# A change to a kernel

A Trainium2 kernel in raw Bass. Each change is traced through the code before it is run; then its result is given, and at the end why.

## The inputs

From the reference program:

~~~python
D_MODEL = 1024
BATCH = 1
SEQ = 256
DEPTH = 1
RWKV_HEADS = 8
RWKV_HD = 64
RWKV_W = RWKV_HEADS * RWKV_HD
DECAY_LORA = 64
ICLR_LORA = 64
VRES_LORA = 32
GATE_LORA = 128
LNX_EPS = 64e-5
SB_HEADS = 8
SB_HD = 64
SB_W = SB_HEADS * SB_HD
SB_BLOCK = 128
MEM_LEN = 256
MEM_HEADS = 4
MEM_HD = 128
MEM_W = MEM_HEADS * MEM_HD
N_BRANCH = 3
BRANCH_W = 512
D_FF = 2816
CONV_W = 3
NORM_EPS = 1e-6
RWKV_SPLITS = (RWKV_W, RWKV_W, RWKV_W, DECAY_LORA, ICLR_LORA, GATE_LORA)
RWKV_COLS = sum(RWKV_SPLITS)
IN_COLS = RWKV_COLS + 3 * SB_W + MEM_W + N_BRANCH * D_MODEL
D_MIX = D_MODEL
ATTN_HEADS = 8
ATTN_HD = 64
ATTN_W = ATTN_HEADS * ATTN_HD
MOBA_BLOCK = 256
MOBA_TOPK = 3
Q_BLOCK = 128
REC_HEADS = 4
REC_DK = 128
REC_DV = 128
REC_W = REC_HEADS * REC_DK
REC_VW = REC_HEADS * REC_DV
REC_CHUNK = 64
PEER_HEADS = 8
PEER_NKEYS = 128
PEER_N = PEER_NKEYS * PEER_NKEYS
PEER_DKEY = 256
PEER_TOPK = 16
PEER_TOKEN_BLOCK = 128
IN_COLS_2 = sum(IN_WIDTHS)
_drawn_inputs = setup_inputs
def setup_inputs(seed=0):
    out = dict(first_inputs(seed))
    for name, value in second_inputs(seed + 1).items():
        if name != "x":
            out[name + "_2"] = value
    return out
def setup_inputs(seed=0):
    import zlib
    import numpy as np
    out = dict(_drawn_inputs(seed))
    spreads = {}
    factors = {'decay_w2': 6.478,
     'iclr_a0': 4.214,
     'k_k': 29.915,
     'k_a': 2.948,
     'lnx_g': 13.854,
     'lnx_b': 30.951,
     'sb_q_norm_g': 18.298,
     'sb_k_norm_g': 15.928,
     'mem_norm_g': 8.0,
     'mem_q_norm_g': 8.0,
     'mem_k_norm_g': 8.0,
     'conv_b': 11.8,
     'rec_lb_logits_2': 3.026,
     'rec_norm_g_2': 46.088,
     'norm2_g_2': 47.09,
     'norm2_g': 4.732,
     'norm1_g_2': 2.788}
    for name, (base, spread) in spreads.items():
        noise = np.random.default_rng([zlib.crc32(name.encode()), seed]).standard_normal(out[name].shape)
        drawn = base * np.exp(spread * noise) if base else spread * noise
        out[name] = __import__('jax').numpy.asarray(drawn.astype(out[name].dtype))
    for name, factor in factors.items():
        out[name] = (out[name] * factor).astype(out[name].dtype)
    return out
~~~

## The kernel

This version passes the check below. Parts that the changes do not touch are left out, as marked.

~~~python
import numpy as np
import concourse.bass as bass
from concourse import mybir
F32 = mybir.dt.float32
U32 = mybir.dt.uint32
F32R = mybir.dt.float32r
ALU = mybir.AluOpType
ACT = mybir.ActivationFunctionType
AX = mybir.AxisListType
P = 128
T = 256
D = 1024
KT = D // P
# ... lines 14 to 22 left out
SLOTS = 4
PAGE = 8 * P
BIG = 3.0e38
DECAY_SCALE = -float(np.exp(-0.5))
N_IN_A, N_SBV, N_MK, N_MV, N_GATE = 26, 4, 4, 4, 24
N_BR, N_OUT, N_UP, N_DOWN = 12, 8, 2 * FT, FT
N_IN2, N_TV, N_QK, N_TI, N_G2, N_OUT2, N_WQ = 8, 4, 8, 4, 4, 8, 16
STAGES = ["in_a", "sbv", "mk", "mv", "gate0", "gate1", "br0", "gate2", "br2", "br1", "out", "up", "down", "in2", "tv", "qk", "ti", "g2", "out2", "wq"]
COUNTS = [N_IN_A, N_SBV, N_MK, N_MV, 8, 8, 4, 8, 4, 4, N_OUT, N_UP, N_DOWN, N_IN2, N_TV, N_QK, N_TI, N_G2, N_OUT2, N_WQ]
PAGE0 = {s: sum(COUNTS[:i]) for i, s in enumerate(STAGES)}
N_PAGES = sum(COUNTS)
SPLIT0 = PAGE0["gate2"] + 2
LATE0, N_LATE = PAGE0["wq"] + SLOTS + 1, N_WQ - SLOTS - 1
# ... lines 36 to 42 stand in the diff
TILE0 = {s: sum(TILES[x] for x in TILED[:i]) for i, s in enumerate(TILED)}
OUT_SEM = {"gate0": ("gate_out", 0), "gate1": ("gate_out", 8), "gate2": ("gate_out", 16),
           "br0": ("branch_out", 0), "br2": ("branch_out", 8), "br1": ("branch_out", 16)}
# ... lines 46 to 51 stand in the diff
        ("lnx_g", 4), ("lnx_b", 4), ("sb_q_g", 1), ("sb_k_g", 1), ("mem_g", 8), ("mem_q_g", 1), ("mem_k_g", 1),
        ("norm2_g", 8), ("conv_w0", 2 * FT), ("conv_w1", 2 * FT), ("conv_w2", 2 * FT), ("conv_b", 2 * FT),
        ("norm1_g_2", 8), ("lb0", 4), ("lb1", 4), ("rec_g", 4), ("norm2_g_2", 8)]
VCOL = {n: sum(c for _, c in VECS[:i]) for i, (n, _) in enumerate(VECS)}
N_VEC = sum(c for _, c in VECS)
# ... lines 57 to 68 left out
def numbered(names):
    return {n: i + 1 for i, n in enumerate(names.split())}
B_PE = numbered("lora_up gate_up kk_sum kk_spread bonus_up vtok near bktok pp0 pairs0 dd0 pairs1 dt0 pairs2 pp1 pairs3 dd1 pairs4 "
                "dt1 pairs5 pp2 pairs6 dd2 pairs7 dt2 pp3 dd3 dt3 pp32 dd32 pp64 dd64 g0 u0 y0 state g1 u1 y1 gn_mean qk_sum "
                "gn_var sbq_spread gn_spread mk_spread z0 z1 cum0 cum1 sbo score mem_flip mem_out")
# ... lines 74 to 80 stand in the diff
H_ACT = {n: i + 1 for i, n in enumerate(["sig", "log", "q", "far", "hn_sq", "hn_root", "gate"])}
H_DVE = {n: i + 1 for i, n in enumerate(["f", "k", "placed", "copied", "hn_mean", "hn_inv"])}
H_PE = {n: i + 1 for i, n in enumerate(["out", "hn_sum", "hn_spread"])}
# ... lines 84 to 108 left out
def build(nc, A):
    sems = {}
    def S(name):
        if name not in sems:
            sems[name] = nc.semaphore(name).__enter__()
        return sems[name]
# ... lines 115 to 117 left out
    vec = sb("vec", [P, N_VEC])
    ring_space = nc.sbuf_tensor("ring_lo", [P, SLOTS, PAGE], F32R)
    ring_lo = ring_space.__enter__()[:, :, :]
    ring_space.__exit__(None, None, None)
    ring = sb("ring", [P, SLOTS, PAGE])
    x = sb("x_res", [P, KT, T])
    hn = sb("h_norm", [P, KT, T])
# ... lines 125 to 129 left out
        def at(off, *shape):
            n = int(np.prod(shape))
            assert off + n <= size, (name, off, n)
            v = whole[:, off:off + n]
            if len(shape) == 2:
                v = v.rearrange("p (a b) -> p a b", b=shape[1])
            if len(shape) == 3:
                v = v.rearrange("p (a b c) -> p a b c", b=shape[1], c=shape[2])
            if len(shape) == 4:
                v = v.rearrange("p (a b c d) -> p a b c d", b=shape[1], c=shape[2], d=shape[3])
            return v
        return space, at
    space1, at = room("arena_mix", ARENA)
# ... lines 143 to 151 left out
    def V(name, i=0):
        return vec[:, VCOL[name] + i:VCOL[name] + i + 1]
    memn = at(0, KT, T)
    proj = at(2048, N_IN_A, T)
# ... lines 156 to 160 left out
    W0 = 20992
    raw_r, raw_k, raw_v = proj[:, 0:4, :], proj[:, 4:8, :], proj[:, 8:12, :]
    tmp1, tmp2, tmp3 = at(W0, 4, T), at(W0 + 1024, 4, T), at(W0 + 2048, 4, T)
    logw, iclr, cc, kk = (at(W0 + 3072 + 1024 * i, 4, T) for i in range(4))
    bT, kT, bonus, gT = (at(W0 + 7168 + 1024 * i, 4, T) for i in range(4))
    AR = at(W0 + 11264, 4, 2, 2, P)
    Vtok = at(W0 + 13312, 2, 512)
    Btok, Ktok = at(W0 + 14336, 512), at(W0 + 14848, 512)
    S1 = at(W0 + 15360, 4, 64)
    fac = at(W0 + 15616, 4, 1)
    mid = at(W0 + 15620, 8)
    lora_w = at(W0 + 15640, 2, 512)
    Y = at(W0 + 16664, 4, T)
    rk_rk = Y
# ... lines 175 to 180 stand in the diff
    Cn, Mn = at(W0 + 6144, ITEMS, NEAR), at(W0 + 6656, ITEMS, NEAR)
    DTn, DDn, PPn = at(W0 + 17688, ITEMS, NEAR), at(W0 + 18712, ITEMS, NEAR), at(W0 + 19224, ITEMS, NEAR)
    D64, PP64 = at(17920, ITEMS, 64), at(18944, ITEMS, 64)
    norm_at = [(at(13824, KT, T), at(19968, T), at(20224, T)), (at(11776, KT, T), at(20480, T), at(20736, T))]
    xg = at(15872, KT, T)
    mem_raw = at(17920, KT, T)
    zc = 3 * P
    sbz, sba = at(W0, 8, zc), at(W0 + 3072, 8, zc)
    sq_of = {"sbq": at(2048, 4, T), "sbk": at(3072, 4, T), "mq": at(4096, 4, T), "mk": at(17920, 4, T)}
    Y_sq = at(18944, 4, T)
    att_z, att_p, att_t = ([at(W0 + 8192 + 2048 * n + 512 * h, 2, T) for h in range(MH)] for n in range(3))
    att_m, att_s, att_r = (at(W0 + 19736 + 8 * n, MH, 2) for n in range(3))
    merged = at(W0 + 14336, KT, T)
    space1.__exit__(None, None, None)
    def typed(start, name, tiles):
        under, space = nc.sbuf_tensor("under_" + name, [P, start], F32), nc.sbuf_tensor(name, [P, tiles, T], F32R)
        under.__enter__()
        ap = space.__enter__()[:, :, :]
        space.__exit__(None, None, None)
        under.__exit__(None, None, None)
        return ap
# ... lines 202 to 207 stand in the diff
    merged_hi, merged_lo = typed(W0 + 6144, "merged_hi", KT), typed(W0 + 14336, "merged_lo", KT)
    late_space = nc.sbuf_tensor("late", [P, 2 * SLOTS + 4, PAGE], F32)
    late = late_space.__enter__()[:, :, :]
    late_space.__exit__(None, None, None)
    normf, y_junk = late[:, N_LATE - SLOTS, :], ring[:, 1, :]
# ... lines 213 to 218 stand in the diff
    HU, UU = 3, 6
    up_u = at2(768, UU, T)
# ... lines 221 to 226 left out
    _, at3 = room("arena_block2", ARENA - 2 * SLOTS * PAGE - 2 * KT * T)
# ... lines 228 to 258 left out
    UVS = 8
# ... lines 260 to 265 left out
    def bank_free(eng, tile):
        if tile >= SLOTS:
            sem, i = OWNER[tile - SLOTS]
            eng.wait_ge(S(sem), i + 1)
    def bank_of(stage, i):
        return bank[(TILE0[stage] + i) % SLOTS]
# ... lines 272 to 276 left out
        def step(ins):
            n[0] += 1
            done(eng, ins, name, n[0])
# ... lines 280 to 282 left out
    def _(sp):
        def load(slot, page, n):
            sp.dma_start(ring[:, slot, :], page).then_inc(S(f"page_in{slot}"), 16)
# ... lines 286 to 289 left out
        for s in range(2, SLOTS):
            load(s, A["pages"][s], 1)
# ... lines 292 to 298 stand in the diff
            load(page % SLOTS, A["pages"][page], 1)
            if PAGE0["out2"] <= page < PAGE0["out2"] + SLOTS:
                load_late(page - PAGE0["out2"])
        for page in range(PAGE0["wq"] - SLOTS, PAGE0["wq"]):
            sp.wait_ge(S("page_done"), page + 1)
            load_late(SLOTS + page % SLOTS)
            if page % SLOTS < SLOTS - 1:
                load_late(2 * SLOTS + page % SLOTS)
            else:
                sp.dma_start(normf, A["normf"]).then_inc(S("normf_in"), 16)
        sp.wait_ge(S("page_done"), PAGE0["wq"] + 1)
# ... lines 310 to 316 left out
    def _(pe):
        mm = nc.tensor.matmul
        def page_ready(page):
            if page in NTH:
                pe.wait_ge(S("lo_ready"), NTH[page])
            elif page >= LATE0:
                pe.wait_ge(S("late_in"), 16 * N_LATE)
            else:
                pe.wait_ge(S(f"page_in{page % SLOTS}"), 16 * (page // SLOTS + 1))
        def products(page, hi, lo):
# ... lines 327 to 334 stand in the diff
            first, n = part or (0, TILES[stage])
            for b in range(first, first + n):
                page = PAGE0[stage] + b
                page_ready(page)
                bank_free(pe, TILE0[stage] + b)
                out, ways = bank_of(stage, b), products(page, hi, lo)
                for tt in range(2 if by_token else 1):
                    for k in range(KT):
                        if ready and b == 0:
                            pe.wait_ge(S(ready[0]), ready[1] + k + 1)
                        for n_, (w, y) in enumerate(ways):
                            w, y = w[:, k * P:(k + 1) * P], y[:, k, :]
                            flags = dict(start=k == 0 and n_ == 0, stop=k == KT - 1 and n_ == len(ways) - 1)
                            if by_token:
                                last = mm(out[:, tt * P:(tt + 1) * P], y[:, tt * P:(tt + 1) * P], w, **flags)
                            else:
                                last = mm(out[:, 0:T], w, y, **flags)
                        if between:
                            between(k)
                last.then_inc(S("page_done"), 1)
        def first_pages(n, stage, hi, lo, ready, late_from):
            for k0, k1 in ((0, late_from), (late_from, KT)):
                for b in range(n):
# ... lines 358 to 368 left out
                    if k1 == KT:
                        last.then_inc(S("page_done"), 1)
        def down():
            for j in range(KT):
                bank_free(pe, TILE0["down"] + j)
                out = bank_of("down", j)
                for k in range(FT):
# ... lines 376 to 384 left out
                    if at == 7:
                        last.then_inc(S("page_done"), 1)
        def branch(stage, n, first=0, last_b=4):
            for b in range(first, last_b):
                page = PAGE0[stage] + b
                page_ready(page)
                for t in range(2):
                    bank_free(pe, TILE0[stage] + 2 * b + t)
                    for k in range(4):
# ... lines 394 to 397 left out
                        for n_, (w, y) in enumerate(ways):
                            last = mm(bank_of(stage, 2 * b + t)[:, 0:T], w[:, t * 512 + k * P:t * 512 + (k + 1) * P], y[:, k, :],
                                      start=k == 0 and n_ == 0, stop=k == 3 and n_ == len(ways) - 1)
                last.then_inc(S("page_done"), 1)
# ... lines 402 to 407 left out
        def token_scale(i, b):
            for tt in range(2):
# ... lines 410 to 416 stand in the diff
            for ft in range(4):
                last = mm(bank[4 + ft // 2][:, (ft % 2) * T:(ft % 2) * T + T], stationary(ft), moving(ft), start=True, stop=True)
# ... lines 419 to 425 left out
        def near_pp(lv):
            pe.wait_ge(S("b_dve"), B_DVE[f"inv{lv - 1}"] if lv else B_DVE["near_ready"])
# ... lines 428 to 434 left out
        def pairs(j):
# ... lines 436 to 438 left out
            else:
                pe.wait_ge(S("b_dve"), B_DVE["near_ready"])
# ... lines 441 to 492 left out
        up4(lambda ft: lora_w[:, 1, ft * P:(ft + 1) * P], lambda ft: proj[:, 13, :], P).then_inc(S("b_pe"), 1)
        a_page(7, 2)
        pe.wait_ge(S("b_dve"), B_DVE["kk_sq"])
# ... lines 496 to 499 left out
        pe.wait_ge(S("b_dve"), B_DVE["kk_inv"])
# ... lines 501 to 508 left out
        pe.wait_ge(S("b_dve"), B_DVE["bonus_in"])
        for j in range(2):
# ... lines 511 to 517 stand in the diff
        last.then_inc(S("b_pe"), 1)
        a_page(17)
        pe.wait_ge(S("b_dve"), B_DVE["scaled"])
# ... lines 521 to 536 left out
        for lv in range(2):
# ... lines 538 to 549 left out
        pe.wait_ge(S("norm_out"), 1)
# ... lines 551 to 559 left out
        pe.wait_ge(S("norm_out"), 2)
# ... lines 561 to 589 left out
        linear("mv", memn, by_token=True, part=(1, 1))
        pe.wait_ge(S("b_dve"), B_DVE["pairs7"])
        chunk_g(0)
        linear("mv", memn, by_token=True, part=(2, 1))
        pe.wait_ge(S("b_act"), B_ACT["dd64"])
        chunk_u(0)
        linear("mv", memn, by_token=True, part=(3, 1))
        chunk_y(0)
        for h in range(8):
            j, ft, o = item(0, h)
            out = bank[4][o:o + 64, ft * 64:(ft + 1) * 64]
# ... lines 601 to 607 stand in the diff
        linear("gate0", hn_hi, hn_lo_early, part=(2, 1))
# ... lines 609 to 611 left out
        linear("gate0", hn_hi, hn_lo_early, part=(3, 1))
# ... lines 613 to 616 left out
        linear("gate0", hn_hi, hn_lo_early, part=(4, 1))
# ... lines 618 to 727 left out
        def by_token(stage, i):
# ... lines 729 to 732 left out
            slot = page % SLOTS
# ... lines 734 to 739 left out
            if tt:
                last.then_inc(S("page_done"), 2)
# ... lines 742 to 850 left out
        def query(b):
# ... lines 852 to 858 left out
            last.then_inc(S("page_done"), 1)
# ... lines 860 to 867 left out
        def first_query(b, tt):
# ... lines 869 to 875 left out
            last.then_inc(S("page_done" if tt else "first_up"), 1)
# ... lines 877 to 926 left out
    def _(act):
        step, _ = chain(act, "act_step")
        A_ = nc.scalar.activation
        act.dma_start(vec[:, :], A["vec"]).then_inc(S("vec_in"), 16)
# ... lines 931 to 933 left out
        def norm_tile(i, stage, k, gain):
            if stage == "out":
# ... lines 936 to 941 left out
                A_(x_hi[:, k, :], new, ACT.Identity, scale=V(gain, k)).then_inc(S("x_hi"), 1)
                return
            act.wait_ge(S(stage + "_out"), k + 1)
            if i < 4:
                A_(x_hi[:, k, :], x[:, k, :], ACT.Identity, scale=V(gain, k)).then_inc(S("x_hi"), 1)
            if i >= 3:
                last = A_(hn[:, k, :], x[:, k, :], ACT.Identity, scale=V(gain, k))
# ... lines 949 to 953 left out
            A_(rtok[:, 2 * col:2 * col + 2].unsqueeze(2), two(bank[b][:, 0:T], P)[:, :, 0:1], ACT.Copy).then_inc(S("rtok_in"), 1)
# ... lines 955 to 962 stand in the diff
        def take(stage, dst, func=ACT.Copy, part=None):
            first, n = part or (0, TILES[stage])
            for b in range(first, first + n):
                act.wait_ge(S("page_done"), PAGE0[stage] + b + 1)
# ... lines 967 to 972 stand in the diff
            if k == 4:
                act.dma_start(const[:, :], A["const"]).then_inc(S("const_in"), 16)
                act.dma_start(mem_raw, A["memT"]).then_inc(S("mem_in"), 16)
# ... lines 976 to 981 left out
        for k in range(KT):
            A_(norm_at[1][0][:, k, :], mem_raw[:, k, :], ACT.Square).then_inc(S("sq"), 1)
        act.wait_ge(S("vec_in"), 16)
# ... lines 985 to 1015 stand in the diff
        last.then_inc(S("b_act"), 1)
        for lv in range(4):
            if lv == 3:
# ... lines 1019 to 1024 stand in the diff
        A_(hn_hi, hn, ACT.Copy).then_inc(S("hn_high"), 1)
        act.wait_ge(S("b_dve"), B_DVE["inv3"])
        for b in range(0, P, NEAR):
            r = slice(b, b + NEAR)
            last = A_(DT[r, :, r], DTn[r, :, :], ACT.Copy)
# ... lines 1030 to 1051 left out
        def g_copy(c):
# ... lines 1053 to 1055 left out
            A_(gp[:, :, 1, :], two(bank[5][:, 0:T], 64), ACT.Copy, scale=-1.0).then_inc(S("b_act"), 1)
# ... lines 1057 to 1168 left out
        for page in range(G2 + 10, PAGE0["br1"] + 3):
            high(page)
        for b in range(4):
            high(PAGE0["br1"] + 3 + b)
            for j in (2 * b, 2 * b + 1):
                act.wait_ge(S("merged_in"), j + 1)
                A_(merged_hi[:, j, :], bank_of("br1", j)[:, 0:T], ACT.Copy).then_inc(S("merged_high"), 1)
# ... lines 1176 to 1206 left out
        for page in range(PAGE0["down"] + 1, PAGE0["in2"]):
# ... lines 1208 to 1226 left out
        def take_tokens(stage, i, first):
            tt = i % 2
            act.wait_ge(S("page_done"), PAGE0[stage] + i + 2 - tt)
            A_(tok2[:, first + i - tt:first + i - tt + 2, tt, :], two(bank_of(stage, i)[:, 0:2 * P], P), ACT.Copy, scale=rtok[:, tt:tt + 1])\
                .then_inc(S(stage + "_out"), 1)
        def h_exp(lv):
# ... lines 1233 to 1236 left out
            A_(e[:, :, 0:half], e[:, :, 0:half], ACT.Exp, scale=-1.0).then_inc(S("h_exp"), 1)
# ... lines 1238 to 1332 left out
        def take_wq(b):
            act.wait_ge(S("page_done"), PAGE0["wq"] + b + 1)
# ... lines 1335 to 1347 left out
        def gelu(n):
# ... lines 1349 to 1354 left out
            A_(e_act[:, s:s + 1], e_gelu[:, s:s + 1], ACT.Copy, scale=gate_p[:, tt, m:m + 1]).then_inc(S("weight_ready"), 1)
            act.wait_ge(S("weight_ready"), n + 1)
            A_(diag[:, s, :], ident, ACT.Copy, scale=e_act[:, s:s + 1]).then_inc(S("diag_ready"), 1)
# ... lines 1358 to 1370 left out
        for b in range(2):
            act.wait_ge(S("page_done"), PAGE0["wq"] + b + 1)
# ... lines 1373 to 1387 left out
        def y_root(tt):
            act.wait_ge(S("y_mean"), tt + 1)
            A_(rs[:, tt:tt + 1], rs[:, tt:tt + 1], ACT.Sqrt, scale=1.0 / D).then_inc(S("y_root"), 1)
# ... lines 1391 to 1408 left out
    def _(dve):
        step, step_n = chain(dve, "dve_step")
        v = nc.vector
        tt_ = v.tensor_tensor
        stt = v.scalar_tensor_tensor
        ts = v.tensor_scalar
        def norm_mean(i):
            dve.wait_ge(S("norm_sum"), i + 1)
            ts(norm_at[i][1], bank[4][:, 0:T], 1.0 / D, 1e-6, ALU.mult, ALU.add).then_inc(S("norm_mean"), 1)
# ... lines 1418 to 1420 left out
        def norm_apply(i, src, gain, dst, out_sem="norm_out"):
            for k in range(KT):
                last = stt(dst[:, k, :], src[:, k, :], V(gain, k), norm_at[i][2], ALU.mult, ALU.mult)
            last.then_inc(S(out_sem), 1)
        def norm_low(i, k, gain):
            dve.wait_ge(S("x_hi"), KT * (i - 2) + k + 1)
            stt(x_lo[:, k, :], x[:, k, :], V(gain, k), x_hi[:, k, :].bitcast(F32), ALU.mult, ALU.subtract)\
                .then_inc(S("x_split"), 1)
        def take(stage, i, b, dst):
            dve.wait_ge(S("page_done"), PAGE0[stage] + b + 1)
            tt_(dst[:, b, :], bank_of(stage, b)[:, 0:T], norm_at[i][2], ALU.mult).then_inc(S(stage + "_out"), 1)
        dve.wait_ge(S("vec_in"), 16)
        for k in range(KT):
# ... lines 1434 to 1449 stand in the diff
            dve.wait_ge(S("b_pe"), B_PE[f"pp{lv - 1}"])
            tt_(Cn, Mn, level(lv + 2), ALU.mult)
# ... lines 1452 to 1456 left out
        def pairs_read(j):
            side, G = j // 4, j % 4
            dve.wait_ge(S("b_pe"), B_PE[f"pairs{j}"])
            for q in range(2):
                pb = bank[4 + q][:, :].rearrange("p (h s t) -> p h s t", h=2, s=2)
                hs = slice(4 * G + q, 4 * G + 4, 2)
                if side == 0:
                    ts(MT[:, hs, :], pb[:, :, 0, :], -1.0, None, ALU.mult)
# ... lines 1465 to 1470 left out
        strict4 = many(cst(C_STRICT), 4)
        c4 = lambda t_: t_.rearrange("p a (c t) -> p a c t", t=P)
# ... lines 1473 to 1508 stand in the diff
        dve.wait_ge(S("b_act"), B_ACT["kk_root"])
        v.reciprocal(row[0:8, :], row[0:8, :]).then_inc(S("b_dve"), 1)
        c8 = cc.rearrange("p a (c t) -> p (a c) t", t=P)
        step(v.tensor_copy(mid.unsqueeze(2), c8[:, :, 63:64]))
        step(tt_(c8, c8, each(mid, P), ALU.subtract))
# ... lines 1514 to 1549 stand in the diff
            stt(DTn[:, q::2, :], two(bank[4 + q][:, 0:T], NEAR), -1.0, half8(C_NEAR + NEAR), ALU.mult, ALU.mult)
            stt(Cn[:, q::2, :], two(bank[4 + q][:, 0:T], NEAR), -1.0, half8(C_NEAR + 2 * NEAR), ALU.mult, ALU.mult)
            last = stt(DDn[:, q::2, :], two(bank[4 + q][:, T:2 * T], NEAR), -1.0, half8(C_LOW1), ALU.mult, ALU.mult)
# ... lines 1553 to 1579 stand in the diff
        near_add(2)
# ... lines 1581 to 1585 left out
        v.tensor_copy(D64[0:32, :, 0:32], DDn[0:32, :, :])
# ... lines 1587 to 1594 stand in the diff
        dve.wait_ge(S("b_act"), B_ACT["fac_exp"])
        tt_(S1, two(bank[4][:, 0:T], 64), fac.broadcast_to([P, 4, 64]), ALU.mult).then_inc(S("b_dve"), 1)
# ... lines 1597 to 1599 left out
        for j in range(2):
            last = stt(Y[:, 2 * j:2 * j + 2, :], two(bank[4 + j][:, :], T), -1.0 / RHD, Y[:, 2 * j:2 * j + 2, :], ALU.mult, ALU.add)
# ... lines 1602 to 1604 left out
        ts(row[0:12, :], bank[6][0:12, 0:T], cst(C_MEAN, 1)[0:12, :], 1e-6, ALU.mult, ALU.add)
        ts(col[:, 0:16], bank[7][:, 0:16], SHD * 1e-6, None, ALU.add)
        ts(col[:, 16:24], bank[7][:, 16:24], MHD * 1e-6, None, ALU.add).then_inc(S("b_dve"), 1)
        dve.wait_ge(S("b_pe"), B_PE["gn_var"])
        ts(row2[0:8, :], bank[4][0:8, 0:T], 1.0 / RHD, 64e-5, ALU.mult, ALU.add).then_inc(S("b_dve"), 1)
# ... lines 1610 to 1628 left out
        def negabs(half):
            r = slice(4 * half, 4 * half + 4)
            dve.wait_ge(S("b_act"), B_ACT[f"z{half}"])
            stt(sba[:, r, :], sbz[:, r, :], -1.0, sbz[:, r, :], ALU.mult, ALU.min).then_inc(S("b_dve"), 1)
# ... lines 1633 to 1638 left out
        def logit(half):
# ... lines 1640 to 1644 left out
            ts(sbz[:, r, :], sbz[:, r, :], 0.0, None, ALU.min).then_inc(S("b_dve"), 1)
# ... lines 1646 to 1650 left out
        def branch(stage, n, b):
            dve.wait_ge(S("page_done"), PAGE0[stage] + b + 1)
# ... lines 1653 to 1666 left out
        def merged_low(j):
            dve.wait_ge(S("merged_high"), j + 1)
            tt_(merged_lo[:, j, :], bank_of("br1", j)[:, 0:T], merged_hi[:, j, :].bitcast(F32), ALU.subtract).then_inc(S("branch_out"), 1)
# ... lines 1670 to 1686 left out
        dve.wait_ge(S("hn_high"), 1)
        tt_(hn_lo, hn, hn_hi.bitcast(F32), ALU.subtract).then_inc(S("b_dve"), 1)
        for h in range(MH):
# ... lines 1690 to 1694 left out
            ts(att_m[:, h, :], att_m[:, h, :], -1.0, None, ALU.mult).then_inc(S("b_dve"), 1)
# ... lines 1696 to 1710 left out
        def add_tile(i, stage, j, gain):
            dve.wait_ge(S("page_done"), DOWN_END[j] if stage == "down" else PAGE0[stage] + j + 1)
# ... lines 1713 to 1716 left out
            tt_(x[:, j, :], bank_of(stage, j)[:, 0:T], x[:, j, :], ALU.add).then_inc(S(stage + "_out"), 1)
# ... lines 1718 to 1739 left out
        def up_take(b):
            dve.wait_ge(S("page_done"), PAGE0["up"] + b + 1)
            if b >= HU:
                dve.wait_ge(S("conv_centre"), b - HU + 1)
            tt_(up_h[b % HU], bank_of("up", b)[:, 0:T], norm_at[2][2], ALU.mult).then_inc(S("up_out"), 1)
        def up_taps(b):
# ... lines 1746 to 1748 left out
            stt(u[:, 1:T], h[:, 0:T - 1], V("conv_w1", b), u[:, 1:T], ALU.mult, ALU.add).then_inc(S("conv_tap"), 1)
            dve.wait_ge(S("conv_tap"), b + 1)
            stt(u[:, 2:T], h[:, 0:T - 2], V("conv_w0", b), u[:, 2:T], ALU.mult, ALU.add).then_inc(S("conv_done"), 1)
# ... lines 1752 to 1757 left out
        def up_low(p):
            dve.wait_ge(S("ff_high"), p + 1)
            dve.wait_ge(S("glu_done"), p + 1)
            tt_(ff_lo[:, p, :], glu[:, p % 2, :], ff_hi[:, p, :].bitcast(F32), ALU.subtract).then_inc(S("ff_split"), 1)
# ... lines 1762 to 1781 left out
        def h_diff(lv):
# ... lines 1783 to 1787 left out
            tt_(eb, cb, cb[:, :, half - 1:half].broadcast_to([P, cb.shape[1], 2 * half]), ALU.subtract).then_inc(S("h_diff"), 1)
# ... lines 1789 to 1819 left out
        def mb_logits(h):
# ... lines 1821 to 1827 left out
            ts(m, m, -slope, None, ALU.mult).then_inc(S("att_z"), 1)
        def mb_share(h):
# ... lines 1830 to 1833 left out
            ts(p_[:, P:3 * P], p_[:, P:3 * P], r_[:, 1:2], None, ALU.mult).then_inc(S("att_p"), 1)
        def cat_low(k):
            dve.wait_ge(S("cat_hi"), k + 1)
            tt_(cat_lo[:, k, :], cat[:, k, :], cat_hi[:, k, :].bitcast(F32), ALU.subtract).then_inc(S("cat_split"), 1)
# ... lines 1838 to 1846 left out
        ts(hk, hf, -1.0, 1.0, ALU.mult, ALU.add).then_inc(S("h_dve"), 1)
# ... lines 1848 to 1858 left out
        for u in range(UNITS):
# ... lines 1860 to 1898 left out
            if u == 13:
                dve.wait_ge(S("h_pe"), H_PE["hn_sum"])
                ts(hrow[0:8, :], bank[4][0:8, 0:P], 1.0 / P, 1e-6, ALU.mult, ALU.add).then_inc(S("h_dve"), 1)
# ... lines 1902 to 1948 left out
        def rank(j):
# ... lines 1950 to 1960 left out
            if j == 0:
                step(last)
                stt(eidx[:, 0, 0:1], top_i[:, 0, 0:1], 7, top_i[:, 1, 0:1], ALU.logical_shift_left, ALU.bitwise_or).then_inc(S("row0_ready"), 1)
# ... lines 1964 to 1992 left out
            ts(soft[:, j, :], sel_v, sel_v[:, 0:1], rtok[:, 2 + tt:3 + tt], ALU.subtract, ALU.mult).then_inc(S("soft_in"), 1)
# ... lines 1994 to 1997 left out
        def experts(j):
# ... lines 1999 to 2001 left out
            ts(gate_p[:, tt, h * TOPK:(h + 1) * TOPK], soft[:, j, :], rinv, None, ALU.mult).then_inc(S("gates_ready"), 1)
# ... lines 2003 to 2014 left out
        PARTS, EARLY = 10, 4
        ranks = [rank(j) for j in range(2 * PH)]
        first = ranks[0]
        next(first)
        dve.wait_ge(S("norm_sum"), 5)
        ts(rtok[:, 2:4], bank[0][:, 0:2], 1.0 / D, 1e-6, ALU.mult, ALU.add).then_inc(S("norm_mean"), 1)
# ... lines 2021 to 2026 left out
        def y_mean(tt):
            dve.wait_ge(S("y_sq"), 2 * tt + 2)
            ts(rs[:, tt:tt + 1], ss[:, tt, 0:1], ss[:, tt, 1:2], D * 1e-6, ALU.add, ALU.add).then_inc(S("y_mean"), 1)
        def y_out(tt):
# ... lines 2031 to 2034 left out
            for j in range(2):
                half = slice(j * 512, j * 512 + 512)
                stt(htok[:, tt, half], bank[2 * tt + j][:, :], rs[:, tt:tt + 1], normf[:, half], ALU.mult, ALU.mult).then_inc(S("final_out"), 1)
# ... lines 2038 to 2046 left out
    def _(pool):
# ... lines 2048 to 2056 stand in the diff
        def gather(n):
            slot, tt, m = n % UVS, n // P, n % P
# ... lines 2059 to 2068 left out
            if n >= UVS:
                pool.wait_ge(S("row_used"), n - UVS + 1)
# ... lines 2071 to 2086 stand in the diff
def kernel(**inputs):
    import concourse.bacc as _bacc
# ... lines 2089 to 2118 left out
    vec = np.concatenate([
# ... lines 2120 to 2142 left out
~~~

## The check

Each version is built for the chip and then run in the instruction-level simulator with its race detector on. The run must end, and the outputs must be finite and agree with the reference within bounds. A version can fail by a data race, a semaphore race, a deadlock, NaN or inf, wrong values, a read of memory that it has not written, or a refusal by the build. The simulator fills memory that was never written with NaN and refuses most reads of bytes that still belong to an earlier tile.

## Change 1, to the kernel above

~~~diff
--- before.py
+++ after.py
@@ -36,7 +36,10 @@
 LATE_SLOT = [2 * SLOTS + i for i in range(SLOTS)] + list(range(N_LATE - SLOTS))
 WHOLE = list(range(PAGE0["qk"], PAGE0["out2"])) + list(range(PAGE0["wq"], N_PAGES))
 EARLY = list(range(PAGE0["gate0"], PAGE0["gate0"] + 16))
-SPLIT = EARLY + [p for p in range(SPLIT0, N_PAGES) if p not in WHOLE]
+SHIFTED, ROWED, FIRST_SPLIT = 14, 5, 7
+FIRSTS = list(range(PAGE0["in_a"] + FIRST_SPLIT, PAGE0["in_a"] + N_IN_A))
+IN_PLACE = FIRSTS + EARLY
+SPLIT = IN_PLACE + [p for p in range(SPLIT0, N_PAGES) if p not in WHOLE]
 NTH = {p: i + 1 for i, p in enumerate(SPLIT)}
 TILED = [s for s in STAGES if s != "wq"]
 TILES = {s: 8 if s == "down" or s[:2] == "br" else COUNTS[STAGES.index(s)] for s in TILED}
@@ -46,6 +49,7 @@
 OUT_SEM["out"] = ("x_split", 0)
 OUT_SEM.update({s: (s + "_out", 0) for s in TILED if s not in OUT_SEM})
 OWNER = [(OUT_SEM[s][0], OUT_SEM[s][1] + i) for s in TILED for i in range(TILES[s])]
+OWNER[SHIFTED:N_IN_A] = [("in_a_copy", i) for i in range(N_IN_A - SHIFTED)]
 DOWN_END = [PAGE0["down"] + (FT * (j + 1) - 1) // 8 + 1 for j in range(KT)]
 A_ORDER = [12, 13] + list(range(4, 8)) + list(range(0, 4)) + list(range(8, 12)) + list(range(14, 26))
 VECS = [("mu", 14), ("norm1_g", 8), ("decay_w0", 4), ("iclr_a0", 4), ("k_k", 4), ("k_a", 4), ("r_k", 4),
@@ -74,7 +78,7 @@
 B_ACT = numbered("lora_act lora_taken gate_taken kk_root exp_to exp_from exp_before fac_exp vtok_taken bktok_taken near_copied "
                  "pp0 pp1 pp2 pp3 placed pp32 dd32 pp64 dd64 g0 u0 y0 g1 u1 y1 qk_root gn_root z0 z1 log0 log1 exp0 exp1 sbo "
                  "mexp0 mexp1 mexp2 mexp3 mem_flip mem_out")
-B_DVE = numbered("lora_in kk_sq kk_mean bonus_in kk_inv cum_ready fac v_ready bonus_done scaled near_read near_ready "
+B_DVE = numbered("lora_in kk_sq kk_mean bonus_in kk_inv cum_ready fac bonus_done scaled near_read near_ready "
                  "pairs0 pairs1 inv0 pairs2 pairs3 pairs4 inv1 pairs5 pairs6 pairs7 inv2 inv3 dd32 state "
                  "qk_sq gn_sq qk_mean gn_mean qk_inv gn_inv sbq mk negabs0 ys0 negabs1 soft0 soft1 "
                  "logit0 attn0 logit1 attn1 sbo_low hn_low mz0 mz1 mz2 mz3 mshare0 mshare1 mshare2 mshare3 mem_low")
@@ -175,6 +179,7 @@
     Gs, Us = at(W0 + 18712, 512), at(W0 + 19224, 512)
     shd = at(W0 + 18712, 4, T)
     row, row2, col = at(W0 + 19736, T), at(W0 + 18200, T), at(W0 + 19992, 32)
+    mu_rest = at(W0 + 20024, SHIFTED)
     ITEMS = 16
     RB, KA, RK = (at(W0 + 2048 * i, ITEMS, P) for i in range(3))
     MT, DT = at(11776, ITEMS, P), at(13824, ITEMS, P)
@@ -202,6 +207,8 @@
     hn_hi, hn_lo = typed(W0 + 6144, "hn_hi", KT), typed(W0 + 16664, "hn_lo", KT)
     hn_lo_early = typed(15872, "hn_lo_early", KT)
     early_hi = [typed(start, f"early_hi{i}", 4).rearrange("p a b -> p (a b)") for i, start in enumerate((19968, W0 + 8192))]
+    first_hi = [typed(start, f"first_hi{i}", 4).rearrange("p a b -> p (a b)") for i, start in enumerate((13824, 14848))]
+    hn_hi_first = typed(9728, "hn_hi_first", KT)
     y_hi, y_lo = typed(18944, "y_hi", 8), typed(11776, "y_lo", 8)
     cat_at = 2 * SLOTS * PAGE + 2 * KT * T + 9216
     cat_hi, cat_lo = typed(cat_at, "cat_hi", KT), typed(cat_at + KT * T, "cat_lo", KT)
@@ -213,6 +220,13 @@
     w_hi, w_lo = (sb(n, [P, SLOTS, PAGE], F32R) for n in ("w_hi", "w_lo"))
     early_hi += [w_hi[:, 0, :], w_hi[:, 1, :]]
     x_hi, x_lo = (sb(n, [P, KT, T], F32R) for n in ("x_hi", "x_lo"))
+    first_hi = [w_hi[:, 0, :], w_hi[:, 1, :]] + first_hi
+    def high_room(page):
+        if page in FIRSTS:
+            return first_hi[page % SLOTS]
+        if page in EARLY:
+            return early_hi[(page - EARLY[0]) % SLOTS]
+        return w_hi[:, page % SLOTS, :]
     ff_space = [nc.sbuf_tensor(n, [P, FT, T], F32R) for n in ("ff_hi", "ff_lo")]
     ff_hi, ff_lo = (m.__enter__()[:, :, :] for m in ff_space)
     space2, at2 = room("arena_ffn", 8192)
@@ -292,7 +306,7 @@
         def load_late(i):
             sp.dma_start(late[:, LATE_SLOT[i], :], A["pages"][LATE0 + i]).then_inc(S("late_in"), 16)
         for page in range(SLOTS, LATE0 - 1):
-            if page - SLOTS in NTH and page - SLOTS not in EARLY:
+            if page - SLOTS in NTH and page - SLOTS not in IN_PLACE:
                 sp.wait_ge(S("lo_ready"), NTH[page - SLOTS])
             else:
                 sp.wait_ge(S("page_done"), page - SLOTS + 1)
@@ -327,8 +341,8 @@
             slot = page % SLOTS
             if page not in NTH:
                 return [(ring[:, slot, :], hn if page in WHOLE else hi)]
-            if page in EARLY:
-                high, low = early_hi[(page - EARLY[0]) % SLOTS], ring_lo[:, slot, :]
+            if page in IN_PLACE:
+                high, low = high_room(page), ring_lo[:, slot, :]
                 return [(high, hi), (high, lo), (low, hi)]
             return [(w_hi[:, slot, :], hi), (w_hi[:, slot, :], lo), (w_lo[:, slot, :], hi)]
         def linear(stage, hi, lo=None, by_token=False, part=None, ready=None, between=None):
@@ -410,7 +424,18 @@
                 last = nc.tensor.transpose(bank[b][:, tt * P:(tt + 1) * P], norm_at[i][2][:, tt * P:(tt + 1) * P], ident)
             last.then_inc(S("rtok_up"), 1)
         def a_page(first, n=1):
-            linear("in_a", xg, part=(first, n))
+            for b in range(first, first + n):
+                if b < ROWED:
+                    linear("in_a", xg, part=(b, 1))
+                    continue
+                if b == ROWED:
+                    pe.wait_ge(S("norm_out"), 1)
+                if b == FIRST_SPLIT:
+                    pe.wait_ge(S("hn_low_early"), 1)
+                if b < FIRST_SPLIT:
+                    linear("in_a", hn, part=(b, 1))
+                else:
+                    linear("in_a", hn_hi_first, hn_lo_early, part=(b, 1))
         def item(c, h):
             return 8 * c + h, h // 2, (h % 2) * 64
         def up4(stationary, moving, K):
@@ -511,7 +536,7 @@
             last = mm(bank[4 + j][:, :], blk64, rk_rk[:, 2 * j:2 * j + 2, :], start=True, stop=True)
         last.then_inc(S("b_pe"), 1)
         a_page(16)
-        pe.wait_ge(S("b_dve"), B_DVE["v_ready"])
+        pe.wait_ge(S("in_a_out"), SHIFTED)
         for tt in range(2):
             for ft in range(4):
                 last = nc.tensor.transpose(bank[6 + tt][:, ft * P:(ft + 1) * P], raw_v[:, ft, tt * P:(tt + 1) * P], ident)
@@ -601,7 +626,7 @@
             mm(out, Btok[:, h * 64:h * 64 + 64], Us[:, h * 64:h * 64 + 64], start=True, stop=False)
             last = mm(out, Ktok[:, h * 64:h * 64 + 64], Vtok[:, 0, h * 64:h * 64 + 64], start=False, stop=True)
         last.then_inc(S("b_pe"), 1)
-        pe.wait_ge(S("hn_low_early"), 1)
+        pe.wait_ge(S("hn_high"), 1)
         linear("gate0", hn_hi, hn_lo_early, part=(0, 1))
         pe.wait_ge(S("b_dve"), B_DVE["state"])
         linear("gate0", hn_hi, hn_lo_early, part=(1, 1), between=lambda h: g_head(1, h))
@@ -955,8 +980,7 @@
         def high(page):
             act.wait_ge(S(f"page_in{page % SLOTS}"), 16 * (page // SLOTS + 1))
             act.wait_ge(S("page_done"), page - 3)
-            w = early_hi[(page - EARLY[0]) % SLOTS] if page in EARLY else w_hi[:, page % SLOTS, :]
-            A_(w, ring[:, page % SLOTS, :], ACT.Copy).then_inc(S("hi_ready"), 1)
+            A_(high_room(page), ring[:, page % SLOTS, :], ACT.Copy).then_inc(S("hi_ready"), 1)
         def high_ahead(page):
             if page + 3 in NTH:
                 high(page + 3)
@@ -967,6 +991,15 @@
                 A_(dst[:, b, :], bank_of(stage, b)[:, 0:T], func).then_inc(S(OUT_SEM[stage][0]), 1)
         def flat(v):
             return v.rearrange("p a b c -> p a (b c)")
+        def a_part(b):
+            act.wait_ge(S("page_done"), PAGE0["in_a"] + b + 1)
+            i = A_ORDER[b]
+            A_(proj[:, i, :], bank_of("in_a", b)[:, 0:T], ACT.Identity, scale=mu_rest[:, i:i + 1]).then_inc(S("in_a_part"), 1)
+        def a_copy(b):
+            act.wait_ge(S("page_done"), PAGE0["in_a"] + b + 1)
+            A_(proj[:, A_ORDER[b], :], bank_of("in_a", b)[:, 0:T], ACT.Copy).then_inc(S("in_a_copy"), 1)
+        def a_high(b):
+            high(PAGE0["in_a"] + b)
         for k in range(KT):
             if k % 4 == 0:
                 act.wait_ge(S(f"x_in{k // 4}"), 16)
@@ -985,31 +1018,62 @@
         act.wait_ge(S("b_dve"), B_DVE["lora_in"])
         A_(proj[0:64, 12, :], proj[0:64, 12, :], ACT.Tanh)
         A_(proj[:, 13, :], proj[:, 13, :], ACT.Sigmoid).then_inc(S("b_act"), 1)
+        act.wait_ge(S("norm_out"), 1)
+        A_(hn_hi_first, hn, ACT.Copy).then_inc(S("hn_first"), 1)
+        a_high(7)
         act.wait_ge(S("b_pe"), B_PE["lora_up"])
         for ft in range(4):
             fc = (ft % 2) * T
             A_(logw[:, ft, :], bank[4 + ft // 2][:, fc:fc + T], ACT.Sigmoid, bias=V("decay_w0", ft))
             last = A_(iclr[:, ft, :], bank[6 + ft // 2][:, fc:fc + T], ACT.Sigmoid, bias=V("iclr_a0", ft))
         last.then_inc(S("b_act"), 1)
+        a_high(8)
+        a_part(5)
+        a_high(9)
+        a_part(6)
         act.wait_ge(S("b_pe"), B_PE["gate_up"])
         A_(gT[:, 0:2, :], two(bank[4][:, :], T), ACT.Copy)
         A_(gT[:, 2:4, :], two(bank[5][:, :], T), ACT.Copy).then_inc(S("b_act"), 1)
+        a_part(7)
+        a_high(10)
+        a_part(8)
+        a_high(11)
         act.wait_ge(S("b_dve"), B_DVE["kk_mean"])
         A_(row[0:8, :], row[0:8, :], ACT.Sqrt).then_inc(S("b_act"), 1)
+        a_part(9)
+        a_high(12)
+        a_part(10)
         act.wait_ge(S("b_dve"), B_DVE["cum_ready"])
         A_(tmp1, cc, ACT.Exp).then_inc(S("b_act"), 1)
+        a_high(13)
+        a_part(11)
         A_(tmp2, cc, ACT.Exp, scale=-1.0).then_inc(S("b_act"), 1)
+        a_high(14)
         A_(tmp3, logw, ACT.Exp).then_inc(S("b_act"), 1)
+        a_part(12)
         act.wait_ge(S("b_dve"), B_DVE["fac"])
         A_(fac, fac, ACT.Exp).then_inc(S("b_act"), 1)
+        a_high(15)
+        a_part(13)
         norm_root(1)
+        a_high(16)
+        a_high(17)
+        a_copy(14)
+        a_high(18)
+        a_copy(15)
         act.wait_ge(S("b_pe"), B_PE["vtok"])
         for tt in range(2):
             last = A_(Vtok[:, tt, :], bank[6 + tt][:, :], ACT.Copy)
         last.then_inc(S("b_act"), 1)
+        a_copy(16)
+        a_high(19)
+        a_copy(17)
+        a_high(20)
         act.wait_ge(S("b_pe"), B_PE["bktok"])
         A_(Btok, bank[6][:, :], ACT.Copy)
         A_(Ktok, bank[7][:, :], ACT.Copy).then_inc(S("b_act"), 1)
+        a_copy(18)
+        a_high(21)
         act.wait_ge(S("b_dve"), B_DVE["near_read"])
         for q in range(2):
             last = A_(Mn[:, q::2, :], two(bank[4 + q][:, 0:T], NEAR), ACT.Copy, scale=-1.0)
@@ -1019,6 +1083,20 @@
                 take("sbv", flat(sbv), part=(0, 3))
             act.wait_ge(S("b_pe"), B_PE[f"pp{lv}"])
             A_(PPn, two(bank[6][:, :], NEAR), ACT.Copy).then_inc(S("b_act"), 1)
+            if lv == 0:
+                a_copy(19)
+                a_high(22)
+                a_high(23)
+                a_copy(20)
+                a_high(24)
+                a_copy(21)
+            if lv == 1:
+                a_copy(22)
+                a_high(25)
+                a_copy(23)
+                a_copy(24)
+            if lv == 2:
+                a_copy(25)
         take("sbv", flat(sbv), part=(3, 1))
         take("mk", mk, part=(0, 2))
         act.wait_ge(S("norm_out"), 1)
@@ -1434,16 +1512,20 @@
             if k % 4 == 0:
                 dve.wait_ge(S(f"x_in{k // 4}"), 16)
             ts(xg[:, k, :], x[:, k, :], V("norm1_g", k), None, ALU.mult).then_inc(S("xg_ready"), 1)
-        def evict(b, shift=False):
+        ts(mu_rest, vec[:, VCOL["mu"]:VCOL["mu"] + SHIFTED], -1.0, 1.0, ALU.mult, ALU.add)
+        def evict(b):
             i = A_ORDER[b]
             dve.wait_ge(S("page_done"), PAGE0["in_a"] + b + 1)
             tt_(proj[:, i, :], bank_of("in_a", b)[:, 0:T], norm_at[0][2], ALU.mult).then_inc(S("in_a_out"), 1)
-            if shift:
-                d = shd[:, b % 4, :]
-                dve.wait_ge(S("in_a_out"), b + 1)
-                tt_(d[:, 1:T], proj[:, i, 0:T - 1], proj[:, i, 1:T], ALU.subtract)
-                step(ts(d[:, 0:1], proj[:, i, 0:1], -1.0, None, ALU.mult))
-                return stt(proj[:, i, :], d, V("mu", i), proj[:, i, :], ALU.mult, ALU.add)
+            d = shd[:, b % 4, :]
+            dve.wait_ge(S("in_a_out"), b + 1)
+            tt_(d[:, 1:T], proj[:, i, 0:T - 1], proj[:, i, 1:T], ALU.subtract)
+            step(ts(d[:, 0:1], proj[:, i, 0:1], -1.0, None, ALU.mult))
+            return stt(proj[:, i, :], d, V("mu", i), proj[:, i, :], ALU.mult, ALU.add)
+        def shift(b):
+            i = A_ORDER[b]
+            dve.wait_ge(S("in_a_part"), b - ROWED + 1)
+            stt(proj[:, i, 1:T], bank_of("in_a", b)[:, 0:T - 1], V("mu", i), proj[:, i, 1:T], ALU.mult, ALU.add).then_inc(S("in_a_out"), 1)
         def level(lv):
             return many(cst(C_NEAR + NEAR * lv, NEAR), ITEMS)
         def near_cross(lv):
@@ -1473,36 +1555,42 @@
         sbq, sbk, mq = proj[:, 14:18, :], proj[:, 18:22, :], proj[:, 22:26, :]
         norm_mean(0)
         norm_inv(0)
-        evict(0, True)
-        evict(1, True).then_inc(S("b_dve"), 1)
-        for b in range(2, 6):
-            last = evict(b, True)
+        evict(0)
+        evict(1).then_inc(S("b_dve"), 1)
+        norm_apply(0, x, "norm1_g", hn)
+        for b in range(2, ROWED):
+            last = evict(b)
         step(last)
+        dve.wait_ge(S("page_done"), PAGE0["in_a"] + ROWED)
+        dve.wait_ge(S("hn_first"), 1)
+        tt_(hn_lo_early, hn, hn_hi_first.bitcast(F32), ALU.subtract).then_inc(S("hn_low_early"), 1)
+        shift(5)
+        dve.wait_ge(S("in_a_out"), 6)
         for ft in range(4):
             last = ts(kk[:, ft, :], raw_k[:, ft, :], V("k_k", ft), None, ALU.mult)
         step(last)
         tt_(tmp2, kk, kk, ALU.mult).then_inc(S("b_dve"), 1)
-        v.memset(DT, 0.0)
         dve.wait_ge(S("b_act"), B_ACT["lora_taken"])
         for ft in range(4):
             last = ts(tmp1[:, ft, :], iclr[:, ft, :], -1.0, V("k_a", ft), ALU.add, ALU.mult)
         step(last)
         stt(raw_k, tmp1, 1.0, raw_k, ALU.add, ALU.mult)
-        evict(6, True)
+        shift(6)
         step(ts(logw, logw, DECAY_SCALE, None, ALU.mult))
         for ft in range(2):
             for c in range(2):
                 r = slice(c * P, (c + 1) * P)
                 v.tensor_tensor_scan(cc[:, ft, r], ones[:, 0:1].broadcast_to([P, P]), logw[:, ft, r], 0.0, ALU.mult, ALU.add)
-        evict(7, True)
+        shift(7)
         dve.wait_ge(S("b_pe"), B_PE["kk_sum"])
         ts(row[0:8, :], bank[6][0:8, 0:T], 1e-24, None, ALU.max).then_inc(S("b_dve"), 1)
         for ft in range(2, 4):
             for c in range(2):
                 r = slice(c * P, (c + 1) * P)
                 v.tensor_tensor_scan(cc[:, ft, r], ones[:, 0:1].broadcast_to([P, P]), logw[:, ft, r], 0.0, ALU.mult, ALU.add)
-        evict(8, True)
-        step(evict(9, True))
+        shift(8)
+        shift(9)
+        dve.wait_ge(S("in_a_out"), 10)
         for ft in range(4):
             last = stt(rk_rk[:, ft, :], raw_r[:, ft, :], V("r_k", ft), raw_k[:, ft, :], ALU.mult, ALU.mult)
         last.then_inc(S("b_dve"), 1)
@@ -1514,36 +1602,32 @@
         tt_(logw, cc, logw, ALU.subtract).then_inc(S("b_dve"), 1)
         mid2 = mid.rearrange("p (a c) -> p a c", c=2)
         tt_(fac, cc[:, :, P - 1:P], mid2[:, :, 1:2], ALU.add).then_inc(S("b_dve"), 1)
-        evict(10, True)
-        evict(11, True)
+        shift(10)
+        shift(11)
         dve.wait_ge(S("b_pe"), B_PE["kk_spread"])
         for j in range(2):
             tt_(kk[:, 2 * j:2 * j + 2, :], kk[:, 2 * j:2 * j + 2, :], two(bank[6 + j][:, :], T), ALU.mult)
-        evict(12, True)
-        evict(13, True).then_inc(S("b_dve"), 1)
+        shift(12)
+        shift(13)
         norm_mean(1)
         dve.wait_ge(S("b_act"), B_ACT["exp_to"])
         for ft in range(4):
             tt_(AR[:, ft, :, 1, :], c4(raw_r)[:, ft, :, :], c4(tmp1)[:, ft, :, :], ALU.mult)
-        evict(14)
+        dve.wait_ge(S("in_a_out"), SHIFTED)
         step(tt_(iclr, iclr, kk, ALU.mult))
         dve.wait_ge(S("b_act"), B_ACT["exp_from"])
         tt_(bT, iclr, tmp2, ALU.mult)
-        evict(15)
         tt_(kT, raw_k, tmp2, ALU.mult)
         dve.wait_ge(S("b_act"), B_ACT["exp_before"])
         dve.wait_ge(S("b_pe"), B_PE["bonus_up"])
-        dve.wait_ge(S("b_dve"), B_DVE["v_ready"])
+        dve.wait_ge(S("in_a_out"), SHIFTED)
         for j in range(2):
             last = tt_(bonus[:, 2 * j:2 * j + 2, :], two(bank[4 + j][:, :], T), raw_v[:, 2 * j:2 * j + 2, :], ALU.mult)
         last.then_inc(S("b_dve"), 1)
         for ft in range(4):
             last = tt_(AR[:, ft, :, 0, :], c4(kk)[:, ft, :, :], c4(tmp3)[:, ft, :, :], ALU.mult)
         last.then_inc(S("b_dve"), 1)
-        evict(16)
         norm_inv(1)
-        evict(17)
-        evict(18)
         dve.wait_ge(S("b_pe"), B_PE["near"])
         half8 = lambda c_: many(cst(c_, NEAR), 8)
         for q in range(2):
@@ -1553,27 +1637,21 @@
         done(dve, last, "b_dve", B_DVE["near_read"])
         tt_(DTn, DTn, level(0), ALU.add)
         tt_(DDn, DDn, level(0), ALU.add).then_inc(S("b_dve"), 1)
-        evict(19)
-        norm_apply(0, x, "norm1_g", hn)
         dve.wait_ge(S("b_act"), B_ACT["near_copied"])
         near_cross(1)
         pairs_read(0)
-        evict(20)
         pairs_read(1)
-        evict(21)
         near_add(0)
         pairs_read(2)
-        evict(22)
         near_cross(2)
         pairs_read(3)
-        evict(23)
-        norm_apply(1, mem_raw, "mem_g", memn)
         pairs_read(4)
-        evict(24)
         near_add(1)
         pairs_read(5)
-        evict(25)
         near_cross(3)
+        dve.wait_ge(S("in_a_copy"), N_IN_A - SHIFTED)
+        v.memset(DT, 0.0)
+        norm_apply(1, mem_raw, "mem_g", memn)
         pairs_read(6)
         tt_(sq_of["sbq"], sbq, sbq, ALU.mult)
         pairs_read(7)
@@ -1587,8 +1665,6 @@
         v.tensor_copy(D64[32:64, :, 32:64], DDn[32:64, :, :])
         dve.wait_ge(S("b_pe"), B_PE["dd32"])
         v.tensor_copy(D64[32:64, :, 0:32], two(bank[7][32:64, :], NEAR)).then_inc(S("b_dve"), 1)
-        dve.wait_ge(S("hn_high"), 1)
-        tt_(hn_lo_early, hn, hn_hi.bitcast(F32), ALU.subtract).then_inc(S("hn_low_early"), 1)
         tt_(col[:, 24:25], V("sb_q_g"), V("sb_k_g"), ALU.mult)
         step(tt_(col[:, 25:26], V("mem_q_g"), V("mem_k_g"), ALU.mult))
         dve.wait_ge(S("b_pe"), B_PE["state"])
@@ -2048,9 +2124,8 @@
         def low(n):
             slot = SPLIT[n] % SLOTS
             pool.wait_ge(S("hi_ready"), n + 1)
-            if SPLIT[n] in EARLY:
-                high = early_hi[(SPLIT[n] - EARLY[0]) % SLOTS].bitcast(F32)
-                nc.gpsimd.tensor_tensor(ring_lo[:, slot, :], ring[:, slot, :], high, ALU.subtract).then_inc(S("lo_ready"), 1)
+            if SPLIT[n] in IN_PLACE:
+                nc.gpsimd.tensor_tensor(ring_lo[:, slot, :], ring[:, slot, :], high_room(SPLIT[n]).bitcast(F32), ALU.subtract).then_inc(S("lo_ready"), 1)
                 return
             nc.gpsimd.tensor_tensor(w_lo[:, slot, :], ring[:, slot, :], w_hi[:, slot, :].bitcast(F32), ALU.subtract)\
                 .then_inc(S("lo_ready"), 1)
@@ -2071,16 +2146,17 @@
             nc.gpsimd.indirect_dma_start(out=uv[slot], out_offset=None, in_=A["experts"],
                                          in_offset=bass.IndirectOffsetOnAxis(ap=eidx[:, tt, m:m + 1], axis=0))\
                 .then_inc(S(f"row_in{slot}"), 16)
-        for i in range(2):
+        def square_tree(i):
             a = norm_at[i][0]
             pool.wait_ge(S("sq"), KT * (i + 1))
-            if i:
-                pool.wait_ge(S("b_dve"), B_DVE["kk_sq"])
             for j, n in enumerate((4, 2, 1)):
                 nc.gpsimd.tensor_tensor(a[:, 0:n, :], a[:, 0:n, :], a[:, n:2 * n, :], ALU.add).then_inc(S("sq_tree"), 1)
                 pool.wait_ge(S("sq_tree"), 3 * i + j + 1)
+        square_tree(0)
         for n in range(len(SPLIT)):
             low(n)
+            if n == 1:
+                square_tree(1)
         for g in range(2 * P):
             gather(g)
     block.__exit__(None, None, None)
~~~

### Trace

1. Hunks in order.
 - SPLIT gains FIRSTS, in_a pages 7..25, ahead of EARLY; NTH shifts by 19.
 - OWNER[14:26] becomes `in_a_copy`.
 - `v_ready` leaves B_DVE.
 - `mu_rest` is placed at W0+20024, 14 columns.
 - first_hi: 13824 and 14848 plus w_hi slots 0, 1. hn_hi_first: 9728..11776. `high_room` picks the buffer.
 - SP's refill wait uses IN_PLACE. PE's `products` and `a_page` change. The `v_ready` and `hn_low_early` waits are replaced.
 - ACT gains a_part, a_copy, a_high. DVE gets evict (0..4) and shift (5..13), hn_lo_early early, DT memset and norm_apply(1) late.
 - Pool: square_tree(1) after low(1), its kk_sq wait gone.

2. Arithmetic of the shift. The old value is y + mu(y[t-1]-y[t]), and (1-mu)y at t=0. a_part gives `scale=mu_rest`, i.e. (1-mu)y. shift adds mu*y[t-1] on columns 1..T-1 from PSUM columns 0..T-2. These agree. Pages 5 and up multiply hn, already normalised, so no norm_at factor is due; pages 0..4 use xg and keep it. A_ORDER[5..13] = 7, 0..3, 8..11, all below 14, so mu_rest is indexed in range. DVE writes mu_rest after vec_in; ACT first reads it after norm_out 1, from a later instruction of the same DVE queue.

3. Is mu_rest in bounds and free? col ends at W0+19992+32 = W0+20024, so it begins just past col. It ends at 20992+20038 = 41030. ARENA's value is left out; `at` asserts it. No printed view covers those columns.

4. Where is w_hi? space1 is exited and the first later allocation kept is w_hi, so w_hi slots 0 and 1 lie on arena 0..2048, which is memn. High pages 8, 9, 12, 13 ... 24, 25 land there. norm_apply(1), the memn writer, now follows `wait_ge(S("in_a_copy"), 12)`, and a_copy(25) waits page_done 26. So every PE read of these buffers is over. The same wait covers the moved DT memset (13824..15872, first_hi[2], [3]).

5. first_hi on norm_at[0][0], 13824..15872. Page 7 goes to 14848. ACT waits norm_out 1, which follows norm_sum, which follows the tree. Closed.

6. hn_hi_first, 9728..11776, ends where norm_at[1][0] and MT begin. proj ends at 8704. Lines 156 to 160 are left out; what shares 9728 is not printed, but sbv, mk and mv are 1024 columns each and would fill 8704..11776 exactly. takes of sbv and mk come on ACT after a_copy(25), that is after page 25, the last reader. hn_lo_early takes xg's bytes: DVE waits page_done 5 (pages 0..4 were the xg readers) and hn_first. It remains for gate0; no printed view writes 15872..17920 in between. gate0 needs hn_hi as well, and the wait on hn_high supplies it; hn_lo_early was waited for at page 7.

7. hi_ready order. ACT's highs read 7, 8, 9 ... 25 in sequence, 19 of them, matching SPLIT; EARLY follows. Each waits page_done page-3, so page-4 has left the same high slot. SP loads page 11 on page_done 8, since page 7 is IN_PLACE. Page 7 waits page_in3 at 32, its second load.

8. Can the engines lock, start? ACT: hn_first, high(7) (page_done 4), wait lora_up. a_page(7,2) follows gate_up, so pages up to 6 precede it. high(8), a_part(5) (page_done 6), high(9), a_part(6) (7), gate_up. All reachable. Page 7 needs hn_low_early, lo_ready 1 and in_a_out 4; page 8 needs in_a_out 5. DVE's evicts 0..4 give that. shift(5) gets part 1 after lora_taken, then kk_sq.

9. Middle. a_part(7), high(10), a_part(8), high(11), kk_mean: DVE needs shifts 6, 7, parts 2, 3, and kk_sum, which PE gives after kk_sq. a_part(9) needs page 9; the old DVE evicted 9 ahead of kk_inv, so PE runs page 9 without waiting for kk_inv. Bank for page 9: in_a_out 6. a_part(10) needs page 10, at worst behind kk_inv, which needs kk_root, already given. Page 12 needs high(12) and in_a_out 9 (shift 8); page 13 needs high(13) and in_a_out 10. Both come.

10. norm_root(1) stands before high(16). Does PE's norm_sum(1) come after page 16? The printed stretch bonus_up, a_page(16), vtok, a_page(17), scaled holds no norm_sum, and the old norm_mean(1) precedes scaled on DVE. So it is before page 16. The tree is after low(1), page 8, and high(8) precedes kk_sq's use. The dropped kk_sq wait guarded no printed overlap: norm_at[1][0] is 11776..13824, and MT's first write is later than norm_mean(1).

11. Vtok transposes write banks 6, 7, whose kk_spread data DVE read before shift(13). `in_a_out` 14 orders that, and raw_v is complete there. Page 16 needs in_a_out 13 and high(16); page 18 needs in_a_copy 1, given before vtok; pages 19 and 20 need copies 2 and 3. Copy 3, a_copy(16), comes after vtok and needs page 16 only.

12. End. After pp0: copies 19..21, highs 22..24. Page 21 precedes pp1, since the old evict(21) preceded near_add(0), which yields inv0. After pp1: a_copy(22), high(25), copies 23, 24; those pages preceded inv1 in the old DVE order. After pp2: a_copy(25). DVE waits for twelve copies only after near_cross(3), which already waited pp2. PE's norm_out 2 wait is after the lv 0..1 loop, with lines 551 to 559 left out; if it stood before pp2 it would lock. ACT takes three sbv pages before pp3, and mk takes follow pp3, which suggests pp2 is earlier. The same caution applies to page 25 against pp1.

13. Same-engine hazards where evicts went. `step(tt_(iclr, iclr, kk))` reads kk written after kk_spread; `wait in_a_out 14` follows shifts issued after that write. rk_rk reads raw_r after in_a_out 10. kk reads raw_k block 7 after in_a_out 6, blocks 4..6 after step(last). sbq's square comes after in_a_copy 12. PSUM: ACT's a_part(b) precedes DVE's shift(b) on one bank, and PE reuses the bank only after in_a_out.

14. Later overlays with the late norm_apply(1): mem_raw (17920..19968) is overwritten by D64 on DVE, after DVE's own wait for inv3, and by ACT's PP64 after inv3. Closed.

15. Numbers: pages 7..25 use three products of hi and lo, dropping only low times low, as gate0 already did. Its effect on sharpened heads and later top-k choices is small but not computable here.

16. Weighing: no printed line gives a fault. The riskiest access is the first_hi/w_hi storage on DT and memn, closed by `dve.wait_ge(S("in_a_copy"), N_IN_A - SHIFTED)`. The remaining risk is a deadlock through left-out PE order, the ARENA bound, and rounding. The forecast is a pass.

Verdict before the run: it passes the check (chance of passing: 77 in 100).

### Result

The version passed the check. It also gave the right result on a Trainium2 chip.

## Why change 1 passed

A near version failed with a data race:

~~~text
RaceCondition: Single-core race (core 0)
READ(arena_mix) without proper synchronization with prior op WRITE(arena_mix) which is DVE instruction #77, but this READ is only synchronized with DVE instructions through #74.
Prior Instruction I-10214 : DVE TensorTensor wait:S[b_pe]>=4 out=[dt.float32@arena_mix_set+27136:[[41200, 128], [1, 512]]] in=[dt.float32@arena_mix_set+27136:[[41200, 128], [1, 512]], dt.float32@bank6_set:[[512, 128], [1, 512]]] op=AluOpType.mult 
[cut]
~~~

From that version to this one:

~~~diff
--- before.py
+++ after.py
@@ -1614,4 +1614,5 @@
         for ft in range(4):
             tt_(AR[:, ft, :, 1, :], c4(raw_r)[:, ft, :, :], c4(tmp1)[:, ft, :, :], ALU.mult)
+        dve.wait_ge(S("in_a_out"), SHIFTED)
         step(tt_(iclr, iclr, kk, ALU.mult))
         dve.wait_ge(S("b_act"), B_ACT["exp_from"])
~~~

The easiest place to break is `step(tt_(iclr, iclr, kk, ALU.mult))`, which reads `kk` after DVE itself multiplied it by the `kk_spread` banks. The old helper `evict(b, shift=True)` held `dve.wait_ge(S("in_a_out"), b + 1)`, so `evict(12, True)` and `evict(13, True)` made DVE wait on its own increments issued after that write. The new `shift(b)` waits only on `in_a_part`, and no other wait printed between the `kk` multiplies and the `iclr` product covers the write. The removed `evict(14)` had no shift and waited only on `page_done`, behind which PE had waited for `in_a_out` only up to 11, issued before the `kk` multiplies, so it was not the cover.

The added `dve.wait_ge(S("in_a_out"), SHIFTED)` restores the cover: the 14th increment comes from `shift(13)`, issued after both `kk` multiplies.

The near version lacks only that line. Its message names a write by DVE #77 with `wait:S[b_pe]>=4`, which is `kk_spread`, at arena element 27136 = 20992 + 3072 + 3072, the start of `kk`, with `bank6` as the other input. The read was ordered only through #74. The reading instruction is cut. The differing line stands directly before `iclr * kk`, and the next printed read of `kk`, for `AR`, already follows a wait for `in_a_out` 14 in both versions, so `iclr * kk` is the reader that the line covers.

The rule comes from the message and a skill page: the Vector engine's DRAIN does not make a same-engine read after write safe. The page measured stale data with no instruction in between and says that one intervening Vector operation removes it. Several stand in between here, so the message shows missing ordering, and harm on the chip was not run.

The trace in hindsight. The forecast was right. Step 13 decided it: it ties the `iclr` product to the `in_a_out` 14 wait after the `kk` write, the pair that raced in the near version. Step 16 ranked the `first_hi` storage as riskiest instead; no run tests that ranking. 

Steps 6, 8 to 10 and 12 rested partly on left-out lines: the views at 8704..11776, the place of `norm_sum`, and PE's page order against pp1 and pp2. The pass settles these doubts about deadlock and overlap, and step 15's doubt about rounding on these inputs. For step 3, the message's row length of 41200 exceeds 41030, so `mu_rest` fits.

To carry over. When a helper that waits on its own engine's semaphore is replaced or its calls are removed, list every later read or write on that engine which those waits covered, including reads and writes of buffers the helper never touched, and find the wait or explicit drain that now covers each.
